# A change to a kernel

A Trainium2 kernel in raw Bass. Each change is traced through the code before it is run; then its result is given, and at the end why.

## The inputs

From the reference program:

~~~python
D_MODEL = 1024
BATCH = 1
SEQ = 256
DEPTH = 1
EPS = 1e-6
CONV_WIDTH = 4
N_BRANCHES = 3
GMLP_WIDTH = D_MODEL
GMLP_GROUPS = 8
GMLP_GROUP_DIM = GMLP_WIDTH // GMLP_GROUPS
GMLP_CHUNK = 128
LRU_WIDTH = D_MODEL
LRU_HEADS = 8
LRU_HEAD_DIM = LRU_WIDTH // LRU_HEADS
LRU_C = 8.0
SSD_WIDTH = D_MODEL
SSD_HEAD_DIM = 64
SSD_HEADS = SSD_WIDTH // SSD_HEAD_DIM
SSD_GROUPS = 4
SSD_HEADS_PER_GROUP = SSD_HEADS // SSD_GROUPS
SSD_STATE = 128
SSD_CHUNK = 128
SSD_CONV_DIM = SSD_WIDTH + 2 * SSD_GROUPS * SSD_STATE
MLP_HIDDEN = 4 * D_MODEL
GMLP_IN = 2 * GMLP_WIDTH
LRU_IN = 2 * LRU_WIDTH
SSD_IN = SSD_WIDTH + SSD_CONV_DIM + SSD_HEADS
GATE_IN = N_BRANCHES * D_MODEL
D_IN = GMLP_IN + LRU_IN + SSD_IN + GATE_IN
SPLIT_POINTS = (GMLP_IN,
                GMLP_IN + LRU_IN,
                GMLP_IN + LRU_IN + SSD_WIDTH,
                GMLP_IN + LRU_IN + SSD_WIDTH + SSD_CONV_DIM,
                GMLP_IN + LRU_IN + SSD_IN)
HEAD_DIM = 64
ATT_HEADS = 8
D_FF = 2816
def setup_inputs(seed=0):
    out = dict(first_inputs(seed))
    for name, value in second_inputs(seed + 1).items():
        if name != "x":
            out[name + "_2"] = value
    return out
def setup_inputs(seed=0):
    import zlib
    import numpy as np
    out = dict(_drawn_inputs(seed))
    spreads = {}
    factors = {'lru_b_r': 8.0,
     'lru_b_i': 6.653,
     'rwkv_w2_2': 2.798,
     'rwkv_k_k_2': 2.768,
     'rwkv_lnx_w_2': 3.679,
     'rwkv_lnx_b_2': 22.2,
     'ffn2_post_g_2': 3.543,
     'attn_out_g_2': 2.824,
     'rwkv_r_k_2': 2.892}
    for name, (base, spread) in spreads.items():
        noise = np.random.default_rng([zlib.crc32(name.encode()), seed]).standard_normal(out[name].shape)
        drawn = base * np.exp(spread * noise) if base else spread * noise
        out[name] = __import__('jax').numpy.asarray(drawn.astype(out[name].dtype))
    for name, factor in factors.items():
        out[name] = (out[name] * factor).astype(out[name].dtype)
    return out
~~~

## The kernel

This version passes the check below. Parts that the changes do not touch are left out, as marked.

~~~python
from contextlib import ExitStack
import numpy as np
import concourse.bass as bass
from concourse import mybir
F32 = mybir.dt.float32
F32R = mybir.dt.float32r
BF16 = mybir.dt.bfloat16
ALU = mybir.AluOpType
ACT = mybir.ActivationFunctionType
AX_X = mybir.AxisListType.X
P = 128
T = 256
D = 1024
KB = D // P
# ... lines 15 to 26 left out
AB = 4
RC = 64
# ... lines 29 to 46 left out
NCOLS = _n
# ... lines 48 to 63 left out
        self.segs, self.mixed, self.tiles, self.rings, self.before = {}, {}, [], [], []
# ... lines 65 to 108 left out
def plan():
# ... lines 110 to 118 left out
    p.seg("gate_a", "w_in", 56, 8, "hn")
# ... lines 120 to 132 left out
    p.seg("att_v", "w_att_v", 0, 4, "hn_mix", by_token=True)
# ... lines 134 to 139 left out
ACT_SEGMENTS = [("z", 8), ("u", 8), ("gt", 8), ("gate_c", 8), ("gate_a", 8), ("gate_b", 8),
# ... lines 141 to 158 left out
class Steps:
    def __init__(self, eng, sem):
        self.eng, self.sem, self.n = eng, sem, 0
    def do(self, ins):
        ins.then_inc(self.sem, 1)
        self.n += 1
# ... lines 165 to 171 stand in the diff
    "v_mm v_gelu v_mean v_sq v_var v_sqrt v_norm rs_turned gws mix_mm "
    "lru_conv ri_mm ri_sig gated_in lru_at lru_q lru_sqrt "
    "hid_t hid_hi acc_done tok_ev tok_sq tok_sd turned op_hi inv_h inv_wide h_root gains_in x_gained "
# ... lines 175 to 179 left out
    "x_mm x_ev sa_mm sa_ev yy_mm ss_mm ss_ev y_sq y_sqrt y_norm y_fm y_inner"
).split()
def allocate(nc, ctx):
# ... lines 183 to 191 left out
    k.cols = sb("cols", [P, NCOLS])
# ... lines 193 to 231 left out
    k.before = k.plan.before
# ... lines 233 to 241 left out
    uses["hn_mix"] = k.segs["att_v"].start + 4
# ... lines 243 to 317 left out
    k.att_v = region(tail, NCH, 512)
# ... lines 319 to 334 left out
    k.xs, k.sa, k.st = units(0), units(512), units(2048)
    k.ysq = k.arena[:, 2560:3072].rearrange("p (c b v) -> p c b v", b=AB, c=2)
    k.ytok = k.pre[:].rearrange("p c (b v) -> p c b v", b=AB)
    k.lora = k.arena[:, tail + 10240:tail + 11776].rearrange("p (w n) -> p w n", w=3)
    return k
def col(k, name, b=0):
    c = COLS[name] + b
    return k.cols[:, c:c + 1]
# ... lines 343 to 391 left out
def sync_program(k, sp, a, out):
# ... lines 393 to 395 left out
    sp.dma_start(k.x[:, 0:4, :], a["x"][:, 0:4, :]).then_inc(k.s["x_in"], 16)
    for t, (dram, index, w) in enumerate(k.plan.tiles):
        slot = t % WRING
        if t == 1:
            sp.dma_start(k.x[:, 4:8, :], a["x"][:, 4:8, :]).then_inc(k.s["x_half"], 16)
        for what in range(2):
            if t == qk.start + 4 * what + 10:
                sp.wait_ge(k.s["evacuated"], qk.slot + 4 * what + 4)
# ... lines 404 to 408 left out
        if t >= WRING:
            sp.wait_ge(k.s["tiles_used"], t - WRING + 1)
        if WRING < t <= WRING + len(late):
            dst, name = late[t - WRING - 1]
            sp.dma_start(dst, a[name]).then_inc(k.s["late_in"], 16)
# ... lines 414 to 419 left out
    for i, (m, half) in enumerate(BY_TOKENS):
        cols = slice(512 * half, 512 * half + 512)
        sp.wait_ge(k.s["tok_ev"], stream_parts(FFN2_P, i + 1))
        sp.dma_start(out[:, m, cols], k.x_tok[:, m, cols]).then_inc(k.s["x_in"], 16)
    sp.wait_ge(k.s["x_in"], 96)
def gpsimd_program(k, pool):
    def low_parts(first, last):
        for t in range(first, last):
            slot, w = t % WRING, k.widths[t]
            pool.wait_ge(k.s["hi_ready"], t + 1)
            for part in (slice(0, w // 2), slice(w // 2, w)):
                last = k.nc.gpsimd.tensor_tensor(k.wlo[:, slot, part], k.raw[:, slot, part],
                                                 k.whi[:, slot, part].bitcast(F32), ALU.subtract)
            last.then_inc(k.s["lo_ready"], 1)
# ... lines 434 to 453 left out
    pool.wait_ge(k.s["lo_ready"], ahead)
# ... lines 455 to 466 left out
def leading(k, pe, t0, n0, op, kt, highs=None):
    pe.wait_ge(k.s["lo_ready"], t0 + LEAD)
# ... lines 469 to 478 left out
    for b in range(0 if highs is None else 1, kt):
        pe.wait_ge(k.s["op_ready"], op.base + b + 1)
        for i in range(LEAD):
            last = block_product(k, k.product[n0 + i][:, 0:T], (t0 + i) % WRING, op, b, kt)
            if b == kt - 1:
                last.then_inc(k.s["tiles_used"], 1)
def tile_product(k, pe, t, n, op, kt, first=False):
    pe.wait_ge(k.s["lo_ready"], t + 1)
    if k.before[n] is not None:
        pe.wait_ge(k.s["evacuated"], k.before[n] + 1)
# ... lines 489 to 492 left out
    last.then_inc(k.s["tiles_used"], 1)
# ... lines 494 to 499 left out
def first_tile(k, pe, op, ps):
    pe.wait_ge(k.s["first_hi"], 1)
# ... lines 502 to 504 left out
    pe.wait_ge(k.s["half_lo"], 1)
    for b in range(4):
        low_product(k, 0, op, ps, b)
    pe.wait_ge(k.s["hi_ready"], 1)
# ... lines 509 to 511 left out
    pe.wait_ge(k.s["lo_ready"], 1)
    for b in range(4, KB):
        last = low_product(k, 0, op, ps, b)
    last.then_inc(k.s["tiles_used"], 1)
def highs_first(k, pe, t, op, ps):
    pe.wait_ge(k.s["hi_ready"], t + 1)
    for b in range(KB):
        high_products(k, t, op, ps, b)
    pe.wait_ge(k.s["lo_ready"], t + 1)
    for b in range(KB):
        last = low_product(k, t, op, ps, b)
    last.then_inc(k.s["tiles_used"], 1)
def dense(k, pe, name, after=None, ahead=None):
    seg = k.segs[name]
    op = k.made[seg.operand]
    if seg.lead:
        leading(k, pe, seg.start, seg.slot, op, seg.kt, highs_before(seg.operand))
    for i in range(seg.lead, seg.n):
        if ahead:
            ahead(i)
        tile_product(k, pe, seg.start + i, seg.slot + i, op, seg.kt, first=i == 0)
        if after:
            after(i)
# ... lines 535 to 540 left out
def token_product(k, pe, t, op, j, n, order, ready=None):
    mm, slot, b = k.nc.tensor.matmul, t % WRING, j % KB
    pe.wait_ge(k.s["lo_ready"], t + 1)
# ... lines 544 to 547 left out
    for m, half in order:
        tok = slice(m * P, (m + 1) * P)
        hi, lo = op.hi[:, b, tok], op.lo[:, b, tok]
        ps, cols = k.bank[2 * m + half][:], slice(512 * half, 512 * half + 512)
        mm(ps, hi, k.whi[:, slot, cols], start=j == 0, stop=False)
        mm(ps, lo, k.whi[:, slot, cols], start=False, stop=False)
        last = mm(ps, hi, k.wlo[:, slot, cols], start=False, stop=j == n - 1)
        if j == n - 1 and (m, half) != (1, 1):
            last.then_inc(k.s["acc_done"], 1)
    if order[-1] == (1, 1):
        last.then_inc(k.s["tiles_used"], 1)
def turn(k, pe, p, src, slots_used):
    pe.wait_ge(k.s["evacuated"], slots_used)
# ... lines 561 to 567 left out
def turn_stream(k, pe, p, slots_used, natural=False):
    pe.wait_ge(k.s["evacuated"], slots_used)
# ... lines 570 to 589 left out
def tensor_program(k, pe):
# ... lines 591 to 596 left out
    for i in range(1, RING):
        highs_first(k, pe, i, k.made["hn"], k.product[xbc.slot + i][:, 0:T])
        if i == 2:
            pe.wait_ge(s["set_up"], 3)
            mm(k.bank[0][:, 0:T], k.ones[:], k.rv[:], start=True, stop=False)
            mm(k.bank[0][:, 0:T], k.ones[:], k.sd[:], start=False, stop=True).then_inc(s["rms_mm"], 1)
    for i in range(RING, xbc.n):
        tile_product(k, pe, xbc.start + i, xbc.slot + i, k.made["hn"], KB)
    dense(k, pe, "z")
    pe.wait_ge(s["late_in"], 128)
# ... lines 607 to 621 left out
    def values(b, order):
        seg, op = k.segs["v"], k.made["hn"]
        slot = (seg.start + b) % WRING
        pe.wait_ge(s["lo_ready"], seg.start + b + 1)
        for m, half in order:
            n = k.segs["z"].slot + 4 + 2 * m + half
            if b == 0:
                pe.wait_ge(s["evacuated"], n + 1)
            tok, cols, ps = slice(m * P, (m + 1) * P), slice(512 * half, 512 * half + 512), k.product[n][:]
            mm(ps, op.hi[:, b, tok], k.whi[:, slot, cols], start=b == 0, stop=False)
            mm(ps, op.lo[:, b, tok], k.whi[:, slot, cols], start=False, stop=False)
            last = mm(ps, op.hi[:, b, tok], k.wlo[:, slot, cols], start=False, stop=b == KB - 1)
            if b == KB - 1 and (m, half) != (1, 1):
                last.then_inc(s["v_mm"], 1)
        if order[-1] == (1, 1):
            last.then_inc(s["tiles_used"], 1)
# ... lines 638 to 667 left out
    def ssd_inputs(i):
# ... lines 669 to 675 left out
        elif i == 2:
# ... lines 677 to 679 left out
        elif i == 4:
            x_by_token(2)
            x_by_token(3)
        elif i == 5:
# ... lines 684 to 687 left out
        elif i == 6:
# ... lines 689 to 691 left out
    def rb(n):
        if n == 0:
            pe.wait_ge(s["rows_made"], 1)
        elif n == 1:
# ... lines 696 to 706 left out
    dense(k, pe, "u", after=ssd_inputs, ahead=v_taken)
# ... lines 708 to 712 left out
    def head_pair(n):
# ... lines 714 to 720 left out
        elif n >= 2:
# ... lines 722 to 737 left out
    dense(k, pe, "xb", after=behind_xb)
# ... lines 739 to 750 left out
    dense(k, pe, "gt", after=spread_groups)
# ... lines 752 to 766 left out
    dense(k, pe, "gate_c", after=behind_gate_c)
    def behind_branch_c(i):
# ... lines 769 to 773 left out
        elif i in (3, 5):
            mix(2 + i // 5)
    dense(k, pe, "branch_c", after=behind_branch_c)
    def recurrent_gates(b):
        if b == 0:
            pe.wait_ge(s["lru_w_in"], 32)
        pe.wait_ge(s["lru_conv"], b // 2 + 1)
        if b >= 2:
# ... lines 782 to 788 stand in the diff
    def last_rows(t, op, n, order):
        for banks in (order[0:2], order[2:3], order[3:4]):
            for i in range(2):
                token_product(k, pe, t + i, op, n - 2 + i, n, banks)
# ... lines 793 to 805 left out
    def mixed(name, order, scale_behind=None):
# ... lines 807 to 811 left out
        for kind, j in m.order[LEAD:]:
            t, slot = m.tile[kind, j], m.slot[kind, j]
            if kind == "down":
                if j == 0:
                    pe.wait_ge(s["evacuated"], m.slot[first] + LEAD)
                if j < n - 2:
                    token_product(k, pe, t, hid, j, n, order)
                elif j == n - 1:
# ... lines 820 to 843 left out
    def behind_rwkv(i):
        if i == LEAD:
            stream_scale(True)
        if i == 6:
            pe.wait_ge(s["rope_in"], 48)
            pe.wait_ge(s["lora_in"], 1)
            pe.wait_ge(s["evacuated"], k.segs["rwkv_in"].slot + LEAD)
            lora(0, k.us[:, 12, :], 0, both_rows).then_inc(s["lora_mm"], 1)
        if i == 9:
            pe.wait_ge(s["lora_sig"], 8)
            pe.wait_ge(s["evacuated"], k.segs["rwkv_in"].slot + 2)
            lora(1, k.us[:, 13, :], 0, both_rows).then_inc(s["lora_mm"], 1)
    dense(k, pe, "rwkv_in", after=behind_rwkv)
    pe.wait_ge(s["late_in"], 128)
# ... lines 858 to 888 left out
    dense(k, pe, "qk", after=behind_qk)
    def values_by_token(i):
        seg, op = k.segs["att_v"], k.made["hn_mix"]
        t = seg.start + i
        slot = t % WRING
        pe.wait_ge(s["lo_ready"], t + 1)
        if i == 0:
            pe.wait_ge(s["evacuated"], k.segs["qk"].slot + 6)
        for m in range(NCH):
            for part in range(2):
                b, cols = 2 * i + part, slice(512 * part, 512 * part + 512)
                hi, lo = (x[:, b, m * P:(m + 1) * P] for x in (op.hi, op.lo))
                ps = k.value_bank[m][:]
                mm(ps, hi, k.whi[:, slot, cols], start=b == 0, stop=False)
                mm(ps, lo, k.whi[:, slot, cols], start=False, stop=False)
                last = mm(ps, hi, k.wlo[:, slot, cols], start=False, stop=b == KB - 1)
            if i == 3 and m == 0:
                last.then_inc(s["vt_mm"], 1)
        last.then_inc(s["tiles_used"], 1)
# ... lines 908 to 935 left out
    def weighted_values(h):
        pe.wait_ge(s["p_ev"], h + 1)
        for it in range(NCH):
            for jt in range(NCH):
                last = mm(k.prob_bank[:, it * 64:it * 64 + 64],
                          k.att_p[:, h % 2, jt * T + it * P:jt * T + (it + 1) * P],
                          k.att_v[:, jt, h * 64:h * 64 + 64], start=jt == 0, stop=jt == NCH - 1)
# ... lines 943 to 1032 left out
        x, y, z, aq, st = k.chain_bank, k.y_bank, k.z4[j], k.aq, k.st
# ... lines 1034 to 1116 left out
    pe.wait_ge(s["evacuated"], k.segs["qk"].slot + 8)
# ... lines 1118 to 1169 left out
    def half_row(n, parts=slice(0, 2)):
        if n == 0:
            pe.wait_ge(s["tt_ev"], nth(2, 5, 5))
        elif n == 1:
# ... lines 1174 to 1181 left out
    def feature_major(n):
        pe.wait_ge(s["y_norm"], n + 1)
        for b in range(AB):
            for i, c_ in enumerate(((1, 2), (0, 3))[n]):
                last = by_head(k.slots[n][:, b * P + i * RC:b * P + (i + 1) * RC], k.ytok[:, c_, b, :], k.stack[:])
        last.then_inc(s["y_fm"], 1)
    for level in range(1, 6):
# ... lines 1189 to 1195 left out
        elif level == 3:
            from_state(1)
        elif level == 4:
            solve(1)
            attention_by_feature()
        elif level == 5:
# ... lines 1202 to 1229 left out
def vector_evacuate(k, v, name, write, first=0, last=None):
    seg = k.segs[name]
    last = seg.n if last is None else last
    for i, j, q in tiles(last - first):
        n = seg.slot + first + i
        v.wait_ge(k.s["tiles_used"], i + (seg.start + first + 1))
        write(i + first, n, j, q, k.product[n][:, 0:T])
def vector_to_scalar(k, v, name, first=0, last=None):
    base = k.act_before[name]
    def write(i, t, j, q, product):
        if base or i >= RING:
            v.wait_ge(k.s["act_out"], i + (base - RING + 1))
        k.nc.vector.tensor_tensor(k.pre[:, (base + first + j) % RING, :], product, k.rs[:],
                                  ALU.mult).then_inc(k.s["evacuated"], 1)
    vector_evacuate(k, v, name, write, first, last)
def make_operand(k, v, steps, name, first, src, scalar=None):
    op = k.made[name]
    if op.free:
        v.wait_ge(k.s["tiles_used"], op.free)
    n = len(src)
    for b in range(n + 1):
# ... lines 1251 to 1256 left out
        if b > 0:
            steps.settle(1 if b < n else 0)
            hi, lo = op.hi[:, first + b - 1, :].bitcast(F32), op.lo[:, first + b - 1, :]
            if scalar is None:
                ins = k.nc.vector.tensor_tensor(lo, src[b - 1], hi, ALU.subtract)
            else:
                ins = k.nc.vector.scalar_tensor_tensor(lo, src[b - 1], scalar(b - 1), hi, ALU.mult, ALU.subtract)
# ... lines 1264 to 1279 left out
def gated_sum(k, v, steps, gate, first=False):
    def write(i, t, j, q, product):
        v.wait_ge(k.s["act_out"], i + (k.act_before[gate] + 1))
        g, m = k.g[:, i, :], k.m[:, i, :]
        if first:
            k.nc.vector.tensor_tensor(m, product, g, ALU.mult).then_inc(k.s["evacuated"], 1)
        else:
            steps.do(k.nc.vector.tensor_tensor(product, product, g, ALU.mult))
            steps.settle()
            k.nc.vector.tensor_tensor(m, product, m, ALU.add).then_inc(k.s["evacuated"], 1)
    return write
def merged_sum(k, v, steps, gate):
    op = k.made["merged"]
    v.wait_ge(k.s["tiles_used"], op.free)
    def write(i, t, j, q, product):
# ... lines 1295 to 1305 left out
        for natural, held in pairs:
            steps.do(k.nc.vector.tensor_tensor(lo[:, held, :], from_[:, natural, :], hi[:, held, :].bitcast(F32),
                                               ALU.subtract))
        steps.settle()
        v.sem_inc(k.s["evacuated"], 1)
        v.sem_inc(k.s["op_ready"], 1)
    return write
def vector_program(k, v):
    s, c, nv = k.s, Small(k), k.nc.vector
    st = Steps(v, s["step_v"])
    nv.memset(k.ones[:], 1.0).then_inc(s["set_up"], 1)
    nv.memset(k.eps[:, 0:1], EPS)
    st.do(nv.memset(k.eps[:, 1:2], GN_EPS))
# ... lines 1319 to 1325 stand in the diff
                                ALU.mult, ALU.subtract).then_inc(s["op_ready"], 1)
    v.wait_ge(s["x_in"], 16)
    for b in range(4):
        v.wait_ge(s["op_hi"], b + 1)
        stream_low(b)
    for half, (high, low) in enumerate((("first_hi", "half_lo"), ("hi_ready", "lo_ready"))):
        v.wait_ge(s[high], 1)
        part = slice(512 * half, 512 * half + 512)
        nv.tensor_tensor(k.wlo[:, 0, part], k.raw[:, 0, part], k.whi[:, 0, part].bitcast(F32),
                         ALU.subtract).then_inc(s[low], 1)
    v.wait_ge(s["x_half"], 16)
# ... lines 1337 to 1339 left out
    for half, folded in enumerate((k.rv, k.sd)):
        v.wait_ge(s["sq"], 4 * half + 4)
# ... lines 1342 to 1344 left out
    vector_rms(k, v, st, "rms_sqrt", 1)
    def padded(dst):
        def write(i, t, j, q, product):
            o = dst[:, at(v, i), 3:3 + T].rearrange("p o t -> p (o t)")
            k.nc.vector.tensor_tensor(o, product, k.rs[:], ALU.mult).then_inc(s["evacuated"], 1)
        return write
# ... lines 1351 to 1356 stand in the diff
    ssd_conv(5)
    vector_evacuate(k, v, "xbc", padded(k.xbc_pad), 15, 16)
    vector_to_scalar(k, v, "z", 0, 1)
    ssd_conv(6)
    vector_to_scalar(k, v, "z", 1, 3)
    ssd_conv(7)
    v.wait_ge(s["late_in"], 128)
    st.do(nv.tensor_copy(k.wdt_hi[:], k.wdt[:]))
    st.settle()
    st.do(nv.tensor_tensor(k.wdt_lo[:], k.wdt[:], k.wdt_hi[:].bitcast(F32), ALU.subtract))
# ... lines 1367 to 1376 left out
    nv.tensor_scalar(c.z[:, 32:40], k.cols[:, COLS["lru_lambda"]:COLS["lru_lambda"] + 8], -1.0, None,
# ... lines 1378 to 1385 left out
    st.do(nv.tensor_scalar(c.um, c.u, 1.0, None, ALU.subtract))
    st.do(nv.reciprocal(c.ru, c.u))
    st.settle(1)
    st.do(nv.tensor_tensor(c.d, c.e, c.um, ALU.subtract))
# ... lines 1390 to 1418 left out
    st.do(nv.tensor_tensor(c.dz, k.bank[1][:, 32:48], c.acs[:, 0:16], ALU.subtract))
# ... lines 1420 to 1424 left out
    nv.tensor_tensor(k.adt_rows[32:64], k.bank[0][32:64, 0:T], k.adt_rows[32:64].bitcast(F32),
                     ALU.subtract).then_inc(s["rows_made"], 1)
# ... lines 1427 to 1513 left out
    def halves(name, first, bank):
        op = k.made[name]
        if op.free:
            v.wait_ge(s["tiles_used"], op.free)
# ... lines 1518 to 1521 left out
        nv.tensor_tensor(lo, two, hi.bitcast(F32), ALU.subtract).then_inc(s["op_ready"], 2)
# ... lines 1523 to 1543 left out
    vector_to_scalar(k, v, "gate_a", 0, 1)
# ... lines 1545 to 1547 left out
    for b in range(1, KB):
        vector_to_scalar(k, v, "gate_a", b, b + 1)
        gated_input(b - 1)
    def lru(half, step):
# ... lines 1552 to 1561 left out
        elif step == 1:
# ... lines 1563 to 1566 left out
        elif step == 2:
            for two, bank in zip(blocks, banks):
                st.do(nv.tensor_tensor_scan(bank[:], wide(k.a[:, two, :]), bank[:], 0.0, ALU.mult, ALU.add))
        elif step == 3:
# ... lines 1571 to 1575 left out
    write = gated_sum(k, v, st, "gate_a")
# ... lines 1577 to 1587 left out
    def token_sums(p, dst, start, order, add):
        for i, (m, half) in enumerate(order):
            if i < 3:
                v.wait_ge(s["acc_done"], 3 * p + i + 1)
            else:
                v.wait_ge(s["tiles_used"], start)
# ... lines 1594 to 1597 left out
    def lows_of(name, src, gain, b):
        op = k.made[name]
        nv.scalar_tensor_tensor(op.lo[:, b, :], src, gain, op.hi[:, b, :].bitcast(F32), ALU.mult,
                                ALU.subtract).then_inc(s["op_ready"], 1)
    def lows_of_turned(name, gain):
        v.wait_ge(s["tiles_used"], k.made[name].free)
# ... lines 1604 to 1610 left out
    st.do(nv.tensor_tensor(c.fold, k.cols[:, fg:fg + 8], k.cols[:, pg:pg + 8], ALU.mult))
    v.wait_ge(s["x_in"], 32)
# ... lines 1613 to 1624 left out
    def low_of_hidden(m, j):
        op = k.made[m.hidden]
        v.wait_ge(s["hid_hi"], hid_done[0] + j + 1)
        if j >= KB:
            v.wait_ge(s["tiles_used"], m.tile["down", j - KB] + 1)
        nv.tensor_tensor(op.lo[:, j % KB, :], k.hid[:, j % KB, :], op.hi[:, j % KB, :].bitcast(F32),
                         ALU.subtract).then_inc(s["op_ready"], 1)
    def mlp():
        m, act = k.mixed["mlp"], k.act_before["mlp"]
        v.wait_ge(s["tiles_used"], k.made[m.hidden].free)
        for j in range(HIDDEN):
            n = m.slot["up", j]
            v.wait_ge(s["act_out"], act + j + 1)
            nv.tensor_tensor(k.hid[:, j % KB, :], k.product[n][:, 0:T], k.pre[:, j % RING, :],
                             ALU.mult).then_inc(s["evacuated"], 1)
# ... lines 1640 to 1651 left out
    for m, half in BY_TOKENS:
        cols = slice(512 * half, 512 * half + 512)
        nv.tensor_tensor(k.f_tok[:, m, cols], k.x_tok[:, m, cols], k.gain_rows[0][:, cols],
# ... lines 1655 to 1663 left out
    def scaled_stream(j):
        if j < 4:
            m, half = BY_TOKENS[j]
            cols = slice(512 * half, 512 * half + 512)
            v.wait_ge(s["inv_h"], 1)
            v.wait_ge(s["x_gained"], j + 1)
            st.do(nv.tensor_scalar(k.x_tok[:, m, cols], k.f_tok[:, m, cols], c.h_inv[:, m:m + 1], None, ALU.mult))
    roots = [0]
    def added(m, half):
        cols = slice(512 * half, 512 * half + 512)
        nv.scalar_tensor_tensor(k.x_tok[:, m, cols], k.f_tok[:, m, cols], c.inv[:, m:m + 1],
                                k.x_tok[:, m, cols], ALU.mult, ALU.add).then_inc(s["tok_ev"], 1)
    sums = [8]
    def renew(p, row):
        def weighted(m, cols):
            return nv.tensor_tensor(k.f_tok[:, m, cols], k.bank[2 * m + cols.start // 512][:, cols.start % 512:cols.start % 512 + cols.stop - cols.start],
                                    row[:, cols], ALU.mult)
# ... lines 1681 to 1708 left out
    def ffn(kind, late=None):
        m, act = k.mixed[kind], k.act_before[kind]
        v.wait_ge(s["tiles_used"], k.made[m.hidden].free)
        for j in range(FF2):
            for part, kind_ in enumerate(("gate", "up")):
                n, ring = m.slot[kind_, j], (2 * j + part) % RING
                v.wait_ge(s["tiles_used"], m.tile[kind_, j] + 1)
                if part == 0 and j >= 2:
                    v.wait_ge(s["act_out"], act + j - 1)
                nv.tensor_tensor(k.pre[:, ring, :], k.product[n][:, 0:T], k.rs[:], ALU.mult).then_inc(s["evacuated"], 1)
                if part == 0 and j:
                    low_of_hidden(m, j - 1)
                if part == 1:
                    v.wait_ge(s["evacuated"], n + 1)
# ... lines 1723 to 1736 left out
    st.do(nv.tensor_tensor(sm[:, 0:15], k.cols[:, prev_g:prev_g + 15], k.cols[:, next_g:next_g + 15], ALU.add))
# ... lines 1738 to 1740 left out
    st.do(nv.tensor_scalar(sm[:, 16:20], k.cols[:, ka:ka + 4], -1.0, 1.0, ALU.mult, ALU.add))
    rk = COLS["rwkv_r_k_2"]
    st.do(nv.tensor_scalar(sm[:, 20:24], k.cols[:, rk:rk + 4], 0.5, None, ALU.mult))
# ... lines 1744 to 1747 left out
    def plain(dst, offset=0):
        def write(i, t, j, q, product):
            o = dst[:, at(v, i), offset:offset + T].rearrange("p o t -> p (o t)")
            nv.tensor_tensor(o, product, k.rs[:], ALU.mult).then_inc(s["evacuated"], 1)
        return write
    first = k.segs["rwkv_in"].slot
    shifted = lambda n: v.wait_ge(s["evacuated"], first + n)
    def shifted_sum(i):
# ... lines 1756 to 1759 left out
        nv.scalar_tensor_tensor(k.us[:, b, :], k.upad[:, b, 2:2 + T], col(k, "rwkv_mu_next_2", b), part,
                                ALU.mult, ALU.add).then_inc(s["evacuated"], 1)
# ... lines 1762 to 1770 left out
    def decay_before():
        st.settle()
        nv.tensor_tensor(wide(k.lx), wide(k.lc), wide(k.lw), ALU.subtract).then_inc(s["l_ex"], 1)
# ... lines 1774 to 1818 left out
    def bonus_values():
        v.wait_ge(s["bonus_mm"], 1)
        v.wait_ge(s["k_swap"], 64)
        for n in range(2):
            nv.tensor_tensor(k.bv[:, 2 * n:2 * n + 2, :], k.bank[2 + n][:].rearrange("p (b t) -> p b t", b=2),
                             k.us[:, 8 + 2 * n:10 + 2 * n, :], ALU.mult).then_inc(s["bonus_ev"], 1)
# ... lines 1825 to 1852 left out
    def rotated_in_part(i, t, j, q, product):
        what, b = i // 4, i % 4
        st.do(nv.tensor_tensor(k.qk[:, i, :], product, k.pre[:, 0, :], ALU.mult))
        nv.tensor_tensor(k.by_sine[what][:, b, :], product, k.pre[:, 1, :], ALU.mult).then_inc(s["evacuated"], 1)
    def rope(what, first, n):
        blocks = slice(first, first + n)
        v.wait_ge(s["k_swap" if what else "q_swap"], 64)
        x = k.qk[:, 4 * what + first:4 * what + first + n, :]
        st.settle()
        nv.tensor_tensor(x, x, k.swapped[what][:, blocks, :], ALU.add).then_inc(s["rope_ev"], 1)
# ... lines 1863 to 1865 left out
    for i, b in enumerate(RWKV_ORDER):
        seg = k.segs["rwkv_in"]
        v.wait_ge(s["tiles_used"], seg.start + i + 1)
# ... lines 1869 to 1874 left out
        elif i == 11:
            decay_scan(1)
        elif i == 13:
# ... lines 1878 to 1880 left out
    for i in range(12):
# ... lines 1882 to 1887 left out
        elif i == 2:
# ... lines 1889 to 1893 left out
        elif i == 3:
            bonus()
        elif i == 5:
            kk_applied()
            kk_and_a()
        elif i == 7:
            decayed_keys()
# ... lines 1901 to 1909 stand in the diff
        v.wait_ge(s["s_mm"], h + 1)
        if h >= 2:
            v.wait_ge(s["p_tr"], h - 1)
        for it in range(NCH):
# ... lines 1914 to 1946 left out
    def attention_lows():
        op = k.made["y_mix"]
        for b in range(AB):
            v.wait_ge(s["y_att_ev"], 2 * (b // 2) + 2)
            nv.scalar_tensor_tensor(op.lo[:, b, :], k.turn_bank[b // 2][:, (b % 2) * T:(b % 2 + 1) * T],
                                    col(k, "attn_out_g_2", b), op.hi[:, b, :].bitcast(F32), ALU.mult,
                                    ALU.subtract).then_inc(s["op_ready"], 1)
# ... lines 1954 to 1984 left out
    def outputs(j):
        v.wait_ge(s["yy_mm"], j + 1)
        y = by_way(units(k.y_bank))
        o = (k.ytok[:, 0:4:3], k.ytok[:, 1:3], k.ytok[:, 2:0:-1], k.ytok[:, 3::-3])[j]
# ... lines 1989 to 1993 left out
    def y_norm(n, stage):
        y = (k.ytok[:, 1:3], k.ytok[:, 0:4:3])[n]
        mean, var, root, inv = (sm[:, c1:c1 + 8].rearrange("p (c b) -> p c b", c=2)
                                for c1 in range(256 + 32 * n, 288 + 32 * n, 8))
        wide4 = lambda x: x.unsqueeze(3).to_broadcast([P, 2, AB, RC])
        st.settle()
        if stage == 0:
            st.do(nv.tensor_reduce(mean, y, AX_X, ALU.add))
# ... lines 2002 to 2014 stand in the diff
    def gains():
        v.wait_ge(s["g_ev"], 1)
        v.wait_ge(s["bonus_ev"], 2)
# ... lines 2018 to 2028 left out
    def rwkv_values(n, b):
        two, y = slice(b, b + 2), from_slot(n, b)
        if b == 0:
            v.wait_ge(s["y_fm"], n + 1)
        st.do(nv.tensor_tensor(y, y, mine(n, k.gout[:, two, :]), ALU.mult))
        st.settle()
        nv.tensor_tensor(y, y, mine(n, k.bv[:, two, :]), ALU.add).then_inc(s["y_mixed"], 1)
    def rwkv_lows(n, b):
# ... lines 2037 to 2043 left out
        last = nv.tensor_tensor(to_operand(op.lo, n, b), from_slot(n, b), to_operand(op.hi, n, b).bitcast(F32), ALU.subtract)
# ... lines 2045 to 2075 left out
    for level in range(1, 6):
# ... lines 2077 to 2083 left out
        elif level == 5:
# ... lines 2085 to 2092 left out
        elif level == 2:
            attention_sums()
        elif level == 3:
# ... lines 2096 to 2101 left out
        y_norm(0, stage)
    rwkv_values(0, 0)
    outputs(3)
    v.wait_ge(s["y_taken"], 4)
# ... lines 2106 to 2113 stand in the diff
        rwkv_values(1, b)
        rwkv_lows(1, b)
    v.wait_ge(s["gains_in"], 32)
    renew(MIX_P, k.gain_rows[2])
# ... lines 2118 to 2123 left out
def high_part(k, act, t):
    t += WRING - 1
    if t < k.total:
        slot, w = t % WRING, k.widths[t]
        act.wait_ge(k.landed[slot], landings(k, t))
        k.nc.scalar.activation(k.whi[:, slot, 0:w], k.raw[:, slot, 0:w], ACT.Copy).then_inc(k.s["hi_ready"], 1)
def scalar_segment(k, act, name, work=None, first=0, last=None):
    seg = k.segs[name]
    last = seg.n if last is None else last
    for i, j, q in tiles(last - first):
        high_part(k, act, seg.start + first + i)
        if work is not None:
            act.wait_ge(k.s["evacuated"], i + (seg.slot + first + 1))
            work(i + first, j, q)
def scalar_function(k, act, name, func, dst, bias=None, first=0):
    base = k.act_before[name]
    def work(i, j, q):
# ... lines 2141 to 2144 left out
        else:
            c = COLS[bias[0]] + bias[1]
            ins = k.nc.scalar.activation(o, src, func, bias=k.cols[:, bass.ds(i + c, 1)])
        ins.then_inc(k.s["act_out"], 1)
    return work
def scalar_program(k, act, a):
# ... lines 2151 to 2157 stand in the diff
    def stream_high(b):
        f(op.hi[:, b, :], k.x[:, b, :], ACT.Copy, scale=col(k, "norm_mix_g", b)).then_inc(s["op_hi"], 1)
    def square(b):
        f(k.sq0[:, b, :], k.x[:, b, :], ACT.Square).then_inc(s["sq"], 1)
# ... lines 2162 to 2169 stand in the diff
    f(k.whi[:, 0, 0:512], k.raw[:, 0, 0:512], ACT.Copy).then_inc(s["first_hi"], 1)
    f(k.whi[:, 0, 512:1024], k.raw[:, 0, 512:1024], ACT.Copy).then_inc(s["hi_ready"], 1)
    act.wait_ge(s["x_half"], 16)
    for b in range(4, KB):
# ... lines 2174 to 2178 left out
    for b in range(4, KB):
        square(b)
    for t in range(3, WRING - 1):
        first_high(t)
# ... lines 2183 to 2188 stand in the diff
        for j in range(2):
            b = 2 * p + j
            last = f(k.conv_bank[p % 3][:, j * T:(j + 1) * T], k.xbc_pad[:, b, 0:T], ACT.Identity,
                     bias=col(k, "ssd_conv_b", b), scale=col(k, "ssd_conv_w", b))
# ... lines 2193 to 2203 left out
    act.wait_ge(s["late_in"], 128)
# ... lines 2205 to 2211 left out
    def v_gelu(i):
# ... lines 2213 to 2215 left out
        else:
            act.wait_ge(s["tiles_used"], k.segs["v"].start + KB)
        f(k.v[:, m, half * 512:half * 512 + 512], k.product[k.segs["z"].slot + 4 + i][:], ACT.Gelu_apprx_tanh, scale=c.rs_col[:, m:m + 1],
          accum_out=c.v_sum[:, i:i + 1]).then_inc(s["v_gelu"], 1)
    def v_square(i):
# ... lines 2221 to 2224 left out
        f(k.v_junk[:, i % 2, :], k.v[:, m, half * 512:half * 512 + 512], ACT.Square, bias=c.v_shift[:, m:m + 1],
# ... lines 2226 to 2274 left out
    for g in range(GROUPS):
        act.wait_ge(s["yz"], 2 * g + 2)
        f(k.gn_sq[:, 2 * g:2 * g + 2, :], k.z[:, 2 * g:2 * g + 2, :], ACT.Square).then_inc(s["gn_sq"], 1)
# ... lines 2278 to 2283 left out
    act.wait_ge(s["evacuated"], k.segs["u"].slot + 8)
    u_gelu(7)(7, 0, 0)
    gt_gelu = lambda n: scalar_function(k, act, "gt", ACT.Gelu_apprx_tanh, k.gt, None, n)
    for i in range(2):
        act.wait_ge(s["evacuated"], k.segs["gt"].slot + i + 1)
# ... lines 2289 to 2291 left out
    def lru_taps(n):
        if n >= 2:
            act.wait_ge(s["lru_conv"], n - 1)
        act.wait_ge(s["evacuated"], k.segs["xb"].slot + 8)
# ... lines 2296 to 2307 left out
    act.dma_start(k.wr, a["lru_w_r"]).then_inc(s["lru_w_in"], 16)
    act.dma_start(k.wi, a["lru_w_i"]).then_inc(s["lru_w_in"], 16)
    scalar_segment(k, act, "branch_c", None, 0, 8)
    for b in range(KB):
        scalar_segment(k, act, "gate_a", scalar_function(k, act, "gate_a", ACT.Sigmoid, k.g, ("b_gate", 0), b), b, b + 1)
# ... lines 2313 to 2318 left out
    def lru_decay(half):
# ... lines 2320 to 2331 left out
        f(k.r[:, h4, :], k.a[:, h4, :], ACT.Square).then_inc(s["lru_at"], 1)
# ... lines 2333 to 2346 left out
    act.dma_start(k.x_tok, a["x_tok"]).then_inc(s["x_in"], 16)
# ... lines 2348 to 2352 left out
    def row_squares(x, total):
        if squared[0] >= 4:
            act.wait_ge(s["tok_sq"], squared[0] - 3)
        f(k.junk[:, squared[0] % 4, :], x, ACT.Square, accum_out=total).then_inc(s["tok_sq"], 1)
# ... lines 2357 to 2359 left out
    def row_root(m, half, scale, bias):
# ... lines 2361 to 2364 left out
        else:
            act.wait_ge(s["step_a"], st.n)
            f(c.sd[:, m:m + 1], a1, ACT.Sqrt, bias=c.ms[:, m:m + 1], scale=scale / D).then_inc(s["tok_sd"], 1)
    def sums_norm(p, start, scale, bias):
        f(c.warm, k.eps[:, 0:1], ACT.Sqrt)
        for i, (m, half) in enumerate(BY_TOKENS):
            if i < 3:
                act.wait_ge(s["acc_done"], 3 * p + i + 1)
            else:
                act.wait_ge(s["tiles_used"], start)
# ... lines 2375 to 2382 left out
    def highs_of_turned(p, name, gain, late):
        op = k.made[name]
        act.wait_ge(s["tiles_used"], op.free)
# ... lines 2386 to 2394 left out
    def high_of_hidden(m, j):
        op = k.made[m.hidden]
        if j >= KB:
            act.wait_ge(s["tiles_used"], m.tile["down", j - KB] + 1)
# ... lines 2399 to 2404 left out
    act.wait_ge(s["tiles_used"], k.made[m.hidden].free)
    mlp_ahead = {m.tile[step] for step in m.order[:-AFTER]}
    def mlp_high(j):
        act.wait_ge(s["evacuated"], m.slot["up", j] + 1)
        high_of_hidden(m, j)
    high_part(k, act, m.tile["up", 0])
    for kind, j in m.order:
        t = m.tile[kind, j]
        if kind == "up":
            n = m.slot["up", j]
            act.wait_ge(s["tiles_used"], t + 1)
            if j >= RING:
                act.wait_ge(s["evacuated"], m.slot["up", j - RING] + 1)
# ... lines 2418 to 2434 left out
    def whole_row(x, total, n):
        act.wait_ge(s["tok_sq"], squared[0])
        f(k.junk[:, 2 * n:2 * n + 2, :].rearrange("p a b -> p (a b)"), x, ACT.Square, accum_out=total).then_inc(s["tok_sq"], 1)
# ... lines 2438 to 2452 left out
    def ffn(kind):
        m = k.mixed[kind]
        act.wait_ge(s["tiles_used"], k.made[m.hidden].free)
        for kind_, j in m.order:
            if (kind_, j) not in m.order[-AFTER:]:
                high_part(k, act, m.tile[kind_, j])
            if kind_ == "gate":
                act.wait_ge(s["evacuated"], m.slot["gate", j] + 1)
# ... lines 2461 to 2464 left out
            elif kind_ == "up" and j == FF2 - 1:
# ... lines 2466 to 2482 left out
    shifted = lambda n: act.wait_ge(s["evacuated"], first + n)
# ... lines 2484 to 2494 left out
    for i in range(15):
# ... lines 2496 to 2500 left out
        elif i == 5:
            shifted(3)
            f(k.us[:, 14, :], k.us[:, 14, :], ACT.Sigmoid).then_inc(s["lora_in"], 1)
        elif i == 7:
            sigmoids(k.lw, 1, "rwkv_w0_2")
        elif i == 9:
            shifted(7)
            for b in range(AB):
                last = f(k.kk_sq[:, b, :], k.us[:, 4 + b, :], ACT.Square, scale=col(k, "rwkv_k_k_2", b))
            last.then_inc(s["kk_norm"], 1)
        elif i == 10:
            for b in range(AB):
                last = f(k.kk[:, b, :], k.us[:, 4 + b, :], ACT.Copy, scale=col(k, "rwkv_k_k_2", b))
        elif i == 11:
            sigmoids(k.ia, 2, "rwkv_a0_2")
        elif i == 13:
# ... lines 2517 to 2519 left out
                    last = f(k.kd[:, 4 * d + b, :], k.ia[:, 4 * d + b, :], ACT.Identity, bias=sm[:, 16 + b:17 + b],
                             scale=col(k, "rwkv_k_a_2", b))
                last.then_inc(s["kd_in"], 1)
# ... lines 2523 to 2529 stand in the diff
            f(k.en, k.lc, ACT.Exp, scale=rate).then_inc(s["decay_exp"], 1)
            shifted(11)
            for b in range(AB):
                last = f(k.turned[:, b, :], k.us[:, b, :], ACT.Copy, scale=sm[:, 20 + b:21 + b])
            last.then_inc(s["r_scaled"], 1)
        elif i == 1:
# ... lines 2536 to 2538 left out
        elif i == 2:
# ... lines 2540 to 2544 left out
        elif i == 3:
# ... lines 2546 to 2549 left out
        elif i == 4:
# ... lines 2551 to 2556 left out
    values = k.segs["att_v"]
    act.wait_ge(s["rs_turned"], 3)
    for m in range(NCH):
        if m == 0:
            act.wait_ge(s["vt_mm"], 1)
# ... lines 2562 to 2567 stand in the diff
        for it in range(NCH):
            x = k.att_s[:, h % 2, it * T:(it + 1) * T]
            last = f(x, x, ACT.Exp, bias=sm[:, 80 + 2 * h + it:81 + 2 * h + it], scale=-1.0,
                     accum_out=sm[:, 96 + 2 * h + it:97 + 2 * h + it])
# ... lines 2572 to 2577 left out
    def attention(p):
# ... lines 2579 to 2582 left out
        elif h < ATT_HEADS:
# ... lines 2584 to 2587 left out
    def attention_highs():
        op = k.made["y_mix"]
        act.wait_ge(s["o_tr"], 1)
        for b in range(AB):
            f(op.hi[:, b, :], k.turn_bank[b // 2][:, (b % 2) * T:(b % 2 + 1) * T], ACT.Copy,
# ... lines 2593 to 2601 stand in the diff
        if level < 5:
            act.wait_ge(s["t_ev"], 10 * (j // 2) + 2 * level + j % 2 + 1)
        f(k.ttc[j], units((k.bank[0], k.bank[3])[j % 2]), ACT.Copy).then_inc(s["tt_ev"], 1)
    def keys_by_token(j, banks):
# ... lines 2606 to 2611 left out
    def output_highs(b):
        hi = k.made["y_mix"].hi
        act.wait_ge(s["y_mixed"], b // 2 + 1)
        f(hi[:, 4 + b:6 + b, 0:P], k.slots[0][:, b * P:(b + 2) * P].rearrange("p (b t) -> p b t", b=2),
          ACT.Copy).then_inc(s["y_hi"], 1)
# ... lines 2617 to 2657 left out
    right_side(3)
    y_root(0)
    solution(3)
    output_highs(0)
# ... lines 2662 to 2669 stand in the diff
                    lambda: scalar_segment(k, act, "out_2", None, KB - AFTER, KB - AFTER + 1))
    scalar_segment(k, act, "out_2", None, KB - AFTER + 1, KB - AFTER + 2)
    stream_norm(MIX_P)
    scalar_segment(k, act, "out_2", None, KB - AFTER + 2, KB)
# ... lines 2674 to 2687 left out
        before = (s < r) if d == 0 else (s > r)
# ... lines 2689 to 2718 left out
def weight_tiles(w):
    rows, cols = w.shape
    w = w.reshape(rows // P, P, cols // P, P).transpose(2, 1, 0, 3)
    return np.ascontiguousarray(w).reshape(cols // P, P, rows)
# ... lines 2723 to 2728 left out
def layouts(i):
# ... lines 2730 to 2756 left out
    cols = np.zeros((P, NCOLS), np.float32)
    for name, c in COLS.items():
# ... lines 2759 to 2761 left out
        cols[:, c:c + x.shape[1]] = x
    h["cols"] = cols
# ... lines 2764 to 2784 left out
~~~

## The check

Each version is built for the chip and then run in the instruction-level simulator with its race detector on. The run must end, and the outputs must be finite and agree with the reference within bounds. A version can fail by a data race, a semaphore race, a deadlock, NaN or inf, wrong values, a read of memory that it has not written, or a refusal by the build. The simulator fills memory that was never written with NaN and refuses most reads of bytes that still belong to an earlier tile.

## Change 1, to the kernel above

~~~diff
--- before.py
+++ after.py
@@ -165,7 +165,7 @@
     def settle(self, back=0):
         self.eng.wait_ge(self.sem, self.n - back)
 SMALL_EVENTS = (
-    "x_in x_half first_hi half_lo consts_in late_in lru_w_in step_v step_a sq rms_mm rms_sqrt hi_ready lo_ready tiles_used evacuated "
+    "x_in x_half first_hi half_lo gain_in consts_in late_in lru_w_in step_v step_a sq rms_mm rms_sqrt hi_ready lo_ready tiles_used evacuated "
     "act_out op_ready set_up taps ssd_silu conv_done dt_mm dt_scaled sp_z sp_act dt_made rows_mm rows_made "
     "xs_tr xs_ev b_tr b_ev cb_mm cbm xdec st_mm st_ev rb_mm e_exp ex_exp mt ce y_mm y_ev "
     "yz gn_sq gn_mm gn_sqrt gn_inv gn_wide gn_done "
@@ -782,7 +782,11 @@
             pe.wait_ge(s["gated_in"], b - 1)
         mm(k.bank[2 + b % 2][:, 0:T], k.wr[:, b, :], k.xb[:, b, :], start=True, stop=True)
         mm(k.bank[2 + b % 2][:, T:512], k.wi[:, b, :], k.xb[:, b, :], start=True, stop=True).then_inc(s["ri_mm"], 1)
-    dense(k, pe, "gate_a", after=recurrent_gates)
+    def two_gates(i):
+        if i % 2:
+            recurrent_gates(i - 1)
+            recurrent_gates(i)
+    dense(k, pe, "gate_a", after=two_gates)
     dense(k, pe, "branch_a")
     dense(k, pe, "gate_b")
     dense(k, pe, "branch_b")
@@ -1319,7 +1323,7 @@
     st.settle()
     v.sem_inc(s["set_up"], 1)
     nv.memset(k.xbc_pad[:, :, 0:3], 0.0)
-    v.wait_ge(s["consts_in"], 16)
+    v.wait_ge(s["gain_in"], 16)
     op = k.made["hn"]
     def stream_low(b):
         nv.scalar_tensor_tensor(op.lo[:, b, :], k.x[:, b, :], col(k, "norm_mix_g", b), op.hi[:, b, :].bitcast(F32),
@@ -1351,6 +1355,7 @@
     def ssd_conv(p):
         conv(k, v, st, p, k.conv_bank[p % 3], k.xbc_pad, k.xc, "ssd_conv_w", 16, ("conv_done", p))
     vector_evacuate(k, v, "xbc", padded(k.xbc_pad), 0, 5)
+    v.wait_ge(s["consts_in"], 16)
     for p in range(5):
         ssd_conv(p)
         vector_evacuate(k, v, "xbc", padded(k.xbc_pad), 2 * p + 5, 2 * p + 7)
@@ -1901,9 +1906,9 @@
             decayed_queries()
         elif i == 9:
             rope(0, 0, 4)
+            rope(1, 0, 2)
+            bonus_values()
             grown_keys(1)
-            bonus_values()
-            rope(1, 0, 2)
     rope(1, 2, 2)
     v.wait_ge(s["att_in"], 16)
     def attention_scores(h):
@@ -2002,13 +2007,18 @@
             st.settle()
             st.do(nv.tensor_scalar(mean, mean, 1.0 / HD, None, ALU.mult))
         elif stage == 1:
-            st.do(nv.tensor_tensor(y, y, wide4(mean), ALU.subtract))
-            st.settle()
-            st.do(nv.tensor_tensor(k.ysq, y, y, ALU.mult))
+            if n:
+                nv.tensor_tensor(y, y, wide4(mean), ALU.subtract).then_inc(s["y_sq"], 1)
+            else:
+                st.do(nv.tensor_tensor(y, y, wide4(mean), ALU.subtract))
+                st.settle()
+                st.do(nv.tensor_tensor(k.ysq, y, y, ALU.mult))
         elif stage == 2:
+            if n:
+                v.wait_ge(s["y_sqrt"], 2)
             nv.tensor_reduce(var, k.ysq, AX_X, ALU.add).then_inc(s["y_sq"], 1)
         else:
-            v.wait_ge(s["y_sqrt"], n + 1)
+            v.wait_ge(s["y_sqrt"], 3 if n else 1)
             st.do(nv.reciprocal(inv, root))
             st.settle()
             nv.tensor_tensor(y, y, wide4(inv), ALU.mult).then_inc(s["y_norm"], 1)
@@ -2106,8 +2116,8 @@
     y_norm(1, 0)
     rwkv_lows(0, 0)
     y_norm(1, 1)
+    rwkv_values(0, 2)
     y_norm(1, 2)
-    rwkv_values(0, 2)
     y_norm(1, 3)
     rwkv_lows(0, 2)
     for b in (0, 2):
@@ -2151,7 +2161,7 @@
     s, c, na = k.s, Small(k), k.nc.scalar
     st = Steps(act, s["step_a"])
     f = na.activation
-    act.dma_start(k.cols[:], a["cols"]).then_inc(s["consts_in"], 16)
+    act.dma_start(k.cols[:, 0:KB], a["cols"][:, 0:KB]).then_inc(s["gain_in"], 16)
     act.wait_ge(s["set_up"], 2)
     f(c.warm, k.eps[:, 0:1], ACT.Sqrt)
     op = k.made["hn"]
@@ -2162,8 +2172,9 @@
     def first_high(t):
         act.wait_ge(k.landed[t], 16)
         f(k.whi[:, t, :], k.raw[:, t, :], ACT.Copy).then_inc(s["hi_ready"], 1)
-    act.wait_ge(s["consts_in"], 16)
+    act.wait_ge(s["gain_in"], 16)
     act.wait_ge(s["x_in"], 16)
+    act.dma_start(k.cols[:, KB:NCOLS], a["cols"][:, KB:NCOLS]).then_inc(s["consts_in"], 16)
     for b in range(4):
         stream_high(b)
     act.wait_ge(k.landed[0], 16)
@@ -2183,6 +2194,8 @@
     act.wait_ge(s["rms_mm"], 1)
     f(k.sd[:], k.bank[0][:, 0:T], ACT.Sqrt, bias=k.eps[:, 0:1], scale=1.0 / D).then_inc(s["rms_sqrt"], 1)
     def first_taps(p):
+        if p == 0:
+            act.wait_ge(s["consts_in"], 16)
         if p >= 3:
             act.wait_ge(s["conv_done"], p - 2)
         act.wait_ge(s["evacuated"], 2 * p + 2)
@@ -2523,7 +2536,7 @@
     for i in range(12):
         if i < 8:
             scalar_segment(k, act, "qk", None, i, i + 1)
-        elif i < 11:
+        elif i < 10:
             scalar_segment(k, act, "att_v", None, i - 8, i - 7)
         if i == 0:
             act.wait_ge(s["l_ex"], 1)
@@ -2562,6 +2575,8 @@
         else:
             act.wait_ge(s["tiles_used"], values.start + 4)
         f(k.att_v[:, m, :], k.value_bank[m][:], ACT.Copy, scale=c.rs_col[:, m:m + 1]).then_inc(s["vt_ev"], 1)
+        if m == 0:
+            scalar_segment(k, act, "att_v", None, 2, 3)
     scalar_segment(k, act, "att_v", None, 3, 4)
     def attention_exp(h):
         act.wait_ge(s["s_red"], h + 1)
@@ -2593,9 +2608,12 @@
               scale=col(k, "attn_out_g_2", b)).then_inc(s["y_att_ev"], 1)
     def y_root(n):
         c0 = 256 + 32 * n
-        act.wait_ge(s["y_sq"], n + 1)
+        act.wait_ge(s["y_sq"], 3 if n else 1)
         f(sm[:, c0 + 16:c0 + 24], sm[:, c0 + 8:c0 + 16], ACT.Sqrt, bias=k.eps[:, 1:2],
           scale=1.0 / HD).then_inc(s["y_sqrt"], 1)
+    def outer_squares():
+        act.wait_ge(s["y_sq"], 2)
+        f(k.ysq, k.ytok[:, 0:4:3], ACT.Square).then_inc(s["y_sqrt"], 1)
     units = lambda bank: bank[:].rearrange("p (u t) -> p u t", u=8)
     def inverse(j, level):
         act.wait_ge(s["tt_mm"], 10 * (j // 2) + 2 * (level - 1) + j % 2 + 1)
@@ -2662,8 +2680,9 @@
     scalar_segment(k, act, "out_2", None, 2, 3)
     act.wait_ge(s["y_taken"], 2)
     act.dma_start(k.arena[:, 12336:12336 + 2 * D], a["gain_rows"][:, 2 * D:4 * D]).then_inc(s["gains_in"], 16)
+    outer_squares()
+    output_highs(2)
     y_root(1)
-    output_highs(2)
     scalar_segment(k, act, "out_2", None, 3, KB - AFTER)
     sums_norm(MIX_P, k.segs["out_2"].start + KB, 1.0, k.eps[:, 0:1])
     highs_of_turned(MIX_P, "hn_ffn2", lambda b: col(k, "ffn2_pre_g_2", b),
~~~

### Trace

1. Hunks in diff order.
- `SMALL_EVENTS` gains the semaphore `gain_in`.
- PE: `recurrent_gates` runs in pairs at odd `i` of `gate_a` (banks 2 and 3, `ri_mm`, `gated_in`).
- Vector: the wait before `stream_low` becomes `gain_in`; a `consts_in` wait is added after xbc evacuations 0 to 4.
- Vector: at `i == 9`, `rope(1, 0, 2)` and `bonus_values` come before `grown_keys(1)`.
- Vector `y_norm`: for n = 1 the squares leave Vector, and the `y_sq` and `y_sqrt` counts shift.
- Vector: `rwkv_values(0, 2)` moves before `y_norm(1, 2)`.
- Scalar: the `cols` DMA is split 0:8 and 8:NCOLS; `first_taps(0)` waits `consts_in`.
- Scalar: segment step att_v 2 moves behind the m = 0 copy of `k.att_v`.
- Scalar: new `outer_squares`, and `y_root(1)` goes after `output_highs(2)`.

2. Split constants: who reads which bytes first? KB = D // P = 8. Scalar's first DMA fills columns 0 to 7 and adds 16 to `gain_in`. The first readers are `stream_high` and `stream_low`, through `col(k, "norm_mix_g", b)`, b = 0..7. Scalar has `act.wait_ge(s["gain_in"], 16)` and Vector `v.wait_ge(s["gain_in"], 16)`. This is right only if `COLS["norm_mix_g"]` is 0; the table is left out, so that base is not shown. Each transfer has its own semaphore, so a wait for 16 means that whole transfer has landed. `gain_in` differs from `gains_in`.

3. The remaining columns. They are written by the DMA issued after the `gain_in` and `x_in` waits. The bytes are disjoint from columns 0:8, which `stream_high` reads meanwhile. Scalar's next printed reader is `first_taps(0)`, with `ssd_conv_b` and `ssd_conv_w`; its new first line waits `consts_in` 16. Vector's evacuations use `k.rs` through `padded`, not `cols`; `ssd_conv(0)` follows the new wait. All later reads on both engines are behind these. The first Sqrt biases come from `k.eps`. Pool's left-out lines are not shown reading `cols`. The issuing instruction waits on first loads and stands behind the `set_up` 2 wait, which Vector's opening memsets meet, so it closes no cycle.

4. Paired gates: are all eight run? `dense` calls `after(i)` for i from `seg.lead` to 7. The old code needed block 0 at i = 0, so the lead is 0. The pairs are (0,1), (2,3), (4,5), (6,7) at i = 1, 3, 5, 7, and `ri_mm` rises in the same order.

5. Can a pair wait on itself? At i = 3, block 2 needs `gated_in` 1 and block 3 needs 2. Vector evacuates gate_a 1, runs `gated_input(0)`, evacuates 2, runs `gated_input(1)`. Those need blocks 0 and 1, issued at i = 1, and tiles 1 and 2, both before i = 3. At i = 7, block 7 needs `gated_in` 6, which is `gated_input(5)` after evacuating tile 6. Block 5 was issued at i = 5 and tile 6 is before tile 7. No wait looks forward.

6. Scalar in that stretch: it may wait for block 0 right after gate_a 0, while PE must first finish tile 1. Tile 1's high part was made WRING - 1 tiles ahead by `high_part`. For an even b, tile b + 1 is needed while Scalar stands at b. Its high is already made, and its bank needs only an earlier evacuation. At b = 6 this is tile 7, the same. Scalar's exact sigmoid waits are left out, but in-order waits on `ri_mm` are satisfiable. Bank reuse is still guarded: block b overwrites bank 2 + b % 2 only after `gated_in >= b - 1`, so block b - 2 has been consumed.

7. Reorder at `i == 9`. `rope_ev` still rises as query, first keys, last keys. `rope(1, 0, 2)` waits `k_swap` 64, which formerly came after `grown_keys(1)`. Does that DMA depend on `grown_keys(1)`? Sync's printed gate for what = 1 is at t = qk.start + 14, with `evacuated >= qk.slot + 8`. Vector evacuated those keys at i = 4..7, before i = 9. The preceding load, t = qk.start + 13, needs `tiles_used >= qk.start + 14 - WRING`. `range(3, WRING - 1)` suggests WRING of at least 5, hence qk.start + 9 at most, the first att_v tile. `values_by_token(0)` waits only for `evacuated` and `lo_ready`. PE lines 908 to 935 and the DMA call are left out, so a tie of that tile to grown keys is not shown.

8. Memory in the same reorder. `bonus_values` writes `k.bv` from banks 2 and 3 and `us` 8..11. `grown_keys` is left out, so whether it reads bytes that `k.bv` covers is not printed. `bonus_values` waits for the swap in both versions. This suggests that `k.bv` takes over swap source bytes rather than key factors; it stays a residual risk. `rope(1, 2, 2)` is still last.

9. Delayed att_v 2 high part: can `vt_mm` depend on it? `high_part` there makes tile att_v.start + 2 + WRING - 1, past att_v 3. `vt_mm` comes from tile att_v.start + 3, whose high part was made earlier. The delayed load needs `tiles_used >= att_v.start + 2`, which the end of tile 1 meets. `hi_ready` still rises in tile order: 0 and 1 in the loop, 2 after m = 0, 3 after m = 1. The m = 1 wait for att_v.start + 4 needs no later tile.

10. `y_norm` counts by hand. `y_norm(0, 2)` sets `y_sq` to 1, `y_root(0)` sets `y_sqrt` to 1. `y_norm(1, 1)` subtracts and sets `y_sq` to 2. `outer_squares` waits 2 and sets `y_sqrt` to 2. `y_norm(1, 2)` waits 2, reduces, sets `y_sq` to 3. `y_root(1)` waits 3 and sets `y_sqrt` to 3; stage 3 waits 3. Each printed increment comes from one engine in order, so no wait is met by another increment.

11. Hazards on `k.ysq` and `k.ytok`. The reduce of n = 0 reads `ysq` before `y_sq` 1, which Scalar has waited for, so the overwrite is safe. The subtract signals on its own completion before Scalar reads chunks 0 and 3. The final multiply reads `y` with no step count for the subtract, but `y_sqrt` 3 was given after `y_sq` 2, which orders it. Shapes agree: `ytok[:, 0:4:3]` is [128, 2, 4, 64], like `ysq` (512 columns). The Trainium skill's ScalarE page gives SBUF operands and Square as ordinary use.

12. Cycle test at the end. Vector does `rwkv_lows(0, 0)`, subtract, `rwkv_values(0, 2)` (`y_mixed` 2), then waits `y_sqrt` 2. Scalar's `output_highs(0)` came earlier. Scalar then does `outer_squares`, `output_highs(2)` (needs `y_mixed` 2, already given), and `y_root(1)` (needs the reduce). Vector's stage 3 follows, then `rwkv_lows(0, 2)`. No loop. `rwkv_values(0, 2)` works in slot 0, whose `y_fm` 1 was awaited at b = 0.

13. Weighing: no printed line shows a fault. The riskiest new access is Scalar's Square of `k.ytok` into `k.ysq`, closed by `act.wait_ge(s["y_sq"], 2)` and, on the way back, `v.wait_ge(s["y_sqrt"], 2)`. What remains open is the base of `norm_mix_g`, hidden readers of `cols`, and the region of `k.bv`. The forecast is that the version passes; if not, a race is likeliest.

Verdict before the run: it passes the check (chance of passing: 83 in 100).

### Result

The version passed the check.

## Why change 1 passed

A near version failed with a data race:

~~~text
RaceCondition: Single-core race (core 0)
READ(cols) without proper synchronization with prior op WRITE(cols) that updates consts_in to 16, but this READ only waited on consts_in >= 0. The prior op is SDMA packets on HWDGE queue of Activation (qActDynamicHW) engines 0,1,2,3,4,5,6,7,8,9,10,11,12,13,14,15 (#1 on engine 0).
Prior Instruction I-1847 : ACT DMACopy wait:S[x_in]>=16 out=[dt.float32@cols_set+8:[[342, 128], [1, 334]]] in=[dt.float32@in_cols_set+8:[[342, 128], [1, 334]]] queue=qActDynamicHW mode=Copy oob_is_err=True cce_op=AluOpType.bypass single_packet=False ant_dge_precooked=True  update:S[consts_in]+=16
[cut]
~~~

From that version to this one (the hunks that bear on the fault; 8 others are left out):

~~~diff
--- before.py
+++ after.py
@@ -2186,4 +2195,6 @@
     f(k.sd[:], k.bank[0][:, 0:T], ACT.Sqrt, bias=k.eps[:, 0:1], scale=1.0 / D).then_inc(s["rms_sqrt"], 1)
     def first_taps(p):
+        if p == 0:
+            act.wait_ge(s["consts_in"], 16)
         if p >= 3:
             act.wait_ge(s["conv_done"], p - 2)
~~~

The weakest place is the second `cols` transfer. Scalar issues it after `x_in` 16, for columns `KB:NCOLS`. The message shows the same transfer: offset 8, 334 of 342 columns, `S[consts_in]+=16`. Scalar's first printed use of those columns is `first_taps(0)`, with `ssd_conv_b` and `ssd_conv_w`.

Without `if p == 0: act.wait_ge(s["consts_in"], 16)` the only wait left there is `evacuated >= 2`. Vector reaches that count inside xbc evacuations 0 to 4, before its own `consts_in` wait, so Vector lends no order. That is the near version's message: a read of `cols` that "only waited on consts_in >= 0". The cut message does not name the reader; `first_taps(0)` is likely, since this wait is the one printed differing line that touches `consts_in`, in the hunk said to bear on the fault.

The rule is in the message and on the DMA page: data has landed only at the full 16, and issuing a transfer earlier on the same engine does not order a later read of the bytes it writes. The other changed handshakes balance. `y_sq` runs 1, 2, 3 on Vector and `y_sqrt` 1, 2, 3 on Scalar, each with its matching wait. The paired gates keep `gated_in >= b - 1` before bank reuse.

On a chip. No chip run of this version is shown, and a pass in the simulator leaves that open.

The trace in hindsight. The forecast was right. Step 3 decided it: it placed the first late reader at `first_taps(0)` and closed it with the new wait. Recounted: block 7 needs `gated_in` 6, the key swap gate is qk.start + 14, and `y_sqrt` ends at 3. Step 13 ranked the `k.ysq` handshake as riskiest; the near run failed at the constants instead. Steps 2, 7 and 8 rested on left-out lines: the base of `norm_mix_g`, the value of WRING and PE work behind att_v, and what `grown_keys` reads beside `k.bv`. The pass settles those, and hidden early readers of `cols`, for the simulator only.

To carry over. When one constant load is split in two with separate semaphores, list for each engine the first reader of the later part and check what orders it behind that transfer, such as a wait for that part's full count on that engine, as here, or an order taken from an engine that has already waited.
